# A change to a kernel

A Trainium2 kernel in Tile. Each change is traced through the code before it is run; then its result is given, and at the end why.

## The inputs

From the reference program:

~~~python
D_MODEL = 1024
BATCH = 1
SEQ = 2048
DEPTH = 1
HEAD_DIM = 64
RWKV_HEADS = 4
RWKV_N = 64
RWKV_W = RWKV_HEADS * RWKV_N
RWKV_DECAY_RANK = 64
RWKV_AAA_RANK = 64
RWKV_GATE_RANK = 128
RWKV_LN_EPS = 64e-5
MLSTM_HEADS = 4
MLSTM_DV = 64
MLSTM_DK = 32
MLSTM_W = MLSTM_HEADS * MLSTM_DV
MLSTM_CONV = 4
MLSTM_CHUNK = 64
GATE_SOFTCAP = 15.0
SWA_Q_HEADS = 4
SWA_KV_HEADS = 2
SWA_WINDOW = 128
SWA_W = SWA_Q_HEADS * HEAD_DIM
SWA_KV_W = SWA_KV_HEADS * HEAD_DIM
FOX_HEADS = 4
FOX_W = FOX_HEADS * HEAD_DIM
ATTN_BLOCK = 128
REL_BUCKETS = 32
REL_MAX_DIST = 128
D_FF = 2816
FFN_CONV = 3
NORM_EPS = 1e-6
RWKV_SPLITS = (RWKV_W, RWKV_W, RWKV_W, RWKV_DECAY_RANK, RWKV_AAA_RANK, RWKV_GATE_RANK)
MLSTM_SPLITS = (2 * MLSTM_HEADS * MLSTM_DK, MLSTM_W, MLSTM_W, MLSTM_HEADS, MLSTM_HEADS)
SWA_SPLITS = (SWA_W, SWA_KV_W, SWA_KV_W)
FOX_SPLITS = (FOX_W, FOX_W, FOX_W, FOX_HEADS)
GROUP_SPLITS = (sum(RWKV_SPLITS), sum(MLSTM_SPLITS), sum(SWA_SPLITS), sum(FOX_SPLITS))
~~~

The reference program's inputs, by name, type and shape:

~~~text
x: float32 [1, 2048, 1024]
w_in: float32 [1, 1024, 3084]
w_out: float32 [1, 1024, 1024]
norm_mix_pre: float32 [1, 1024]
norm_mix_post: float32 [1, 1024]
norm_ffn_pre: float32 [1, 1024]
norm_ffn_post: float32 [1, 1024]
rwkv_mu: float32 [1, 1024]
rwkv_w0: float32 [1, 256]
rwkv_w_up: float32 [1, 64, 256]
rwkv_a0: float32 [1, 256]
rwkv_a_up: float32 [1, 64, 256]
rwkv_g_up: float32 [1, 128, 256]
rwkv_k_k: float32 [1, 256]
rwkv_k_a: float32 [1, 256]
rwkv_r_k: float32 [1, 4, 64]
rwkv_ln_w: float32 [1, 256]
rwkv_ln_b: float32 [1, 256]
mlstm_conv_w: float32 [1, 4, 256]
mlstm_conv_b: float32 [1, 256]
mlstm_b_i: float32 [1, 4]
mlstm_b_f: float32 [1, 4]
mlstm_norm: float32 [1, 256]
swa_sinks: float32 [1, 4]
fox_b_f: float32 [1, 4]
rel_bias: float32 [32, 4]
ffn_w_up: float32 [1, 1024, 5632]
ffn_conv_w: float32 [1, 3, 2816]
ffn_conv_b: float32 [1, 2816]
ffn_w_down: float32 [1, 2816, 1024]
~~~

## The kernel

This version passes the check below. Parts that the changes do not touch are left out, as marked.

~~~python
import math
from contextlib import ExitStack
import numpy as np
import concourse.bass as bass
import concourse.tile as tile
from concourse import mybir
F32 = mybir.dt.float32
F16 = mybir.dt.float16
BF16 = mybir.dt.bfloat16
F32R = mybir.dt.float32r
I32 = mybir.dt.int32
AF = mybir.ActivationFunctionType
ALU = mybir.AluOpType
AX = mybir.AxisListType
PSUM = bass.MemoryType.PSUM
DRAM = bass.MemoryType.DRAM
RMAX = bass.bass_isa.ReduceOp.max
T, D, P, C, KT = 2048, 1024, 128, 512, 8
NC = T // C
NSUB = C // P
DFF, NF = 2816, 22
W = 256
# ... lines 23 to 32 left out
def _constants():
# ... lines 34 to 61 left out
    for g, ks in groups.items():
        g0 = at
        for k in ks:
# ... lines 65 to 67 left out
            parts.append(v)
# ... lines 69 to 73 left out
for _n, _w in (("mu", 8), ("w0", 2), ("a0", 2), ("k_k", 2), ("k_a", 2), ("r_k", 2), ("cw", 8), ("cb", 2),
               ("g1", 8), ("g2", 8), ("fw", 66), ("fb", 22)):
# ... lines 76 to 84 left out
def _layout(inp):
    a = {k: np.asarray(v) for k, v in inp.items()}
    d = {}
    d["x"] = a["x"].reshape(T, D)
    w = a["w_in"].reshape(KT, P, 3084).transpose(1, 0, 2)
# ... lines 90 to 99 left out
    wo = a["w_out"].reshape(KT, P, D).transpose(1, 0, 2)
    d["w_o"] = np.stack([np.ascontiguousarray(wo[:, :, :512]).reshape(P, -1), np.ascontiguousarray(wo[:, :, 512:]).reshape(P, -1)])
    up = a["ffn_w_up"].reshape(2, 4, P, 2, NF, P).transpose(4, 2, 3, 0, 1, 5)[:, :, ::-1]
    d["w_up"] = np.ascontiguousarray(up).reshape(NF, P, KT * 2 * P)
# ... lines 104 to 107 left out
    fw = a["ffn_conv_w"].reshape(3, NF, P).transpose(2, 1, 0).reshape(P, 66)
    d["pcol"] = np.concatenate([col(a["rwkv_mu"]), col(a["rwkv_w0"]), col(a["rwkv_a0"]), col(a["rwkv_k_k"]), col(a["rwkv_k_a"]),
                                col(a["rwkv_r_k"]), cw, col(a["mlstm_conv_b"]), col(a["norm_mix_pre"]), col(a["norm_ffn_pre"]),
                                fw, col(a["ffn_conv_b"])], 1)
# ... lines 112 to 117 left out
    return {k: np.ascontiguousarray(v) for k, v in d.items()}
class Trunk:
    def __init__(self, tc, A, out, ctx, phases=None):
        self.tc, self.nc, self.A, self.out, self.ctx = tc, tc.nc, A, out, ctx
        self.phases = phases or ("1", "2", "N")
        self.twice = False
    def pool(self, ctx, name, bufs=1, space=None, side=None):
        kw = {} if space is None else {"space": space}
        if side is not None:
            kw["side"] = side
        if space != DRAM:
            kw["reuse_waits"] = "tile"
        return ctx.enter_context(self.tc.tile_pool(name=name, bufs=bufs, **kw))
    def setup(self):
        nc, ctx, A = self.nc, self.ctx, self.A
        nc.scalar.add_instruction(mybir.InstLoadActFuncSet(name=nc.get_next_instruction_name(), ins=[], outs=[], act_func_set_id=6))
        cst = self.cst = self.pool(ctx, "cst")
        self.small = self.pool(ctx, "small", bufs=2)
        self.dram = self.pool(ctx, "dram", space=DRAM)
# ... lines 137 to 139 left out
        self.pc = {k: pc[:, lo:hi] for k, (lo, hi) in _PCOL.items()}
        pr = self.prt = cst.tile([P, _NPR], F32, name="pr")
        for k, (lo, hi) in _PROW.items():
# ... lines 143 to 163 left out
        by = lambda p, n: [[d.tile([p, C], F32, name=f"{n}{h}{c}") for c in range(NC)] for h in range(4)]
# ... lines 165 to 167 left out
        self.vS = d.tile([T, 256], F16, name="vS")
        self.vF = d.tile([T, 512], F16, name="vF")
# ... lines 170 to 192 left out
    def split_w(self, pool, tag, srcs, n, ug, bufs=None):
# ... lines 194 to 197 left out
        for i, s in enumerate(srcs):
# ... lines 199 to 201 left out
            pieces.append(st)
# ... lines 203 to 212 left out
        hi = pool.tile([P, n], F16, name="hi_" + tag, **kw)
        lo = pool.tile([P, n], F16, name="lo_" + tag, **kw)
        for i, st in enumerate(pieces):
            sl = slice(i * w, i * w + w)
            if self.twice and len(srcs) > 1:
# ... lines 218 to 221 left out
        v8 = lambda t: t.rearrange("p (k n) -> p k n", k=KT)
        return v8(hi), v8(lo), uo
    def gemm_cm(self, ps, w, u, n0=0, nn=P, step=C):
# ... lines 225 to 227 left out
        for t in range(0, C, step):
            sl = slice(t, t + step)
            for k in range(KT):
                nc.tensor.matmul(ps[:, sl], lhsT=hi[:, k, n0:n0 + nn], rhs=uh[:, k, sl], start=k == 0, stop=False)
                nc.tensor.matmul(ps[:, sl], lhsT=hi[:, k, n0:n0 + nn], rhs=ul[:, k, sl], start=False, stop=False)
                nc.tensor.matmul(ps[:, sl], lhsT=lo[:, k, n0:n0 + nn], rhs=uh[:, k, sl], start=False, stop=k == KT - 1)
    def gemm_tm(self, ps, u, sl, w, n0, nn):
# ... lines 235 to 237 left out
        for k in range(KT):
            nc.tensor.matmul(ps, lhsT=uh[:, k, sl], rhs=hi[:, k, n0:n0 + nn], start=k == 0, stop=False)
            nc.tensor.matmul(ps, lhsT=uh[:, k, sl], rhs=lo[:, k, n0:n0 + nn], start=False, stop=False)
            nc.tensor.matmul(ps, lhsT=ul[:, k, sl], rhs=hi[:, k, n0:n0 + nn], start=False, stop=k == KT - 1)
# ... lines 242 to 251 left out
    def norm_u(self, pool, x, n, grow, U, i, h=None, bufs=1):
        nc = self.nc
        if h is None:
            h = pool.tile([P, 2, D], F16, name="hl", tag="hl", bufs=bufs)
# ... lines 256 to 278 left out
    def stage1(self):
        nc = self.nc
        cu, cr, cf = self.cu, self.cr_, self.cf
        up = self.pool(cu, "u", side="right")
        sw = self.pool(cu, "small_w", bufs=2, side="right")
        U = self.U = [up.tile([P, 2, KT, C], F16, name=f"U{c}") for c in range(NC)]
# ... lines 285 to 287 left out
        with ExitStack() as cx:
            self.stage = self.pool(cx, "st", bufs=2, side="right")
            self.wp = self.pool(cx, "w", side="right")
            self.rin = self.pool(cx, "rin", bufs=2, side="right")
            self.psg = self.pool(cx, "psg", bufs=3, space=PSUM, side="right")
            xp = self.pool(cx, "x", side="right")
            sx = self.pool(cx, "small_x", bufs=2, side="right")
            grow = self.gain_row(xp, 0)
            w = {}
            def unorm(c):
                self.small = sx
                for i in range(NSUB):
                    x, h = None, None
                    if c < NC - 1:
                        slot = lambda n, k: U[n].rearrange("p s k c -> p (s k c)")[:, k * 2 * D:(k + 1) * 2 * D]
                        x, h = (slot(3, i), slot(2, i)) if c < NC - 2 else (slot(3, i % 2), slot(3, 2 + i % 2))
# ... lines 304 to 313 left out
            for c in range(NC):
                if c < NC - 1:
# ... lines 316 to 321 left out
                if c == NC - 1:
                    cx.close()
                self.rwkv_units(c)
        self.fillers(cf)
    def rwkv_pools(self, ctx):
# ... lines 327 to 329 left out
        self.psa = self.pool(ctx, "ps_ra", bufs=2, space=PSUM)
        self.psb = self.pool(ctx, "ps_rb", bufs=2, space=PSUM)
# ... lines 332 to 366 left out
        ps = self.psg.tile([P, C], F32, name="psg")
        self.gemm_cm(ps, w[j], self.uv[c], step=C)
# ... lines 369 to 388 left out
        self.small = self.sr
# ... lines 390 to 393 left out
    def rwkv_unit(self, c, hp, half):
        nc, cr, ident = self.nc, self.cr, self.ident
        r0 = c * C + half * W
        hs = slice(hp * P, (hp + 1) * P)
# ... lines 398 to 411 left out
        ps = bank()
        nc.tensor.matmul(ps[:, 0:W], lhsT=self.wau[0:64, hs], rhs=wd[0:64], start=True, stop=True)
# ... lines 414 to 423 left out
        ps = bank()
        nc.tensor.matmul(ps[:, 0:W], lhsT=self.wau[64:128, hs], rhs=wd[64:128], start=True, stop=True)
# ... lines 426 to 431 left out
        ps = bank()
# ... lines 433 to 458 left out
        for i in range(2):
            sl = slice(i * P, (i + 1) * P)
            nc.tensor.matmul(psG[:, sl], lhsT=sg[:, sl], rhs=self.gup[:, hs], start=True, stop=True)
# ... lines 462 to 471 left out
        nc.gpsimd.tensor_tensor(out=bi, in0=bi, in1=self.pr["ln_b"][:, hs].unsqueeze(1).to_broadcast([P, 2, P]), op=ALU.add)
# ... lines 473 to 479 left out
        ps = bank()
# ... lines 481 to 495 left out
        ps = bank()
# ... lines 497 to 504 left out
        B = cr.tile([32, 16, 16], F32, name="B")
# ... lines 506 to 531 left out
        ps = bank2()
# ... lines 533 to 536 left out
        ps = bank2()
# ... lines 538 to 542 left out
        ps = bank2()
# ... lines 544 to 615 left out
        nc.gpsimd.tensor_tensor(out=Yi, in0=Yi, in1=self.pr["ln_w"][:, hs].unsqueeze(1).to_broadcast([P, 2, P]), op=ALU.mult)
        nc.vector.tensor_tensor(out=Y4, in0=Y4, in1=bon, op=ALU.add)
        nc.vector.tensor_tensor(out=Yi, in0=Yi, in1=gt, op=ALU.mult)
        nc.sync.dma_start(out=self.y[r0:r0 + W, hs].rearrange("(i p) d -> p i d", p=P), in_=Yi)
    def fillers(self, ctx):
        nc = self.nc
        fp = self.stage = self.pool(ctx, "f", side="right")
        self.twice = True
        self.small = self.pool(ctx, "small_f", bufs=2, side="right")
        psf = self.pool(ctx, "ps_f", bufs=2, space=PSUM, side="right")
        cm_ = ExitStack()
        fb = self.pool(cm_, "fb", side="right")
        mnorm = self.row(fb, "mnorm")
        zs = lambda: fp.tile([P, C], F32, name="zs", tag="zs", bufs=4)
        def cm(j, fn, cs=range(NC), w=None):
            w = w or self.split_w(fp, "fm", [self.A["w_cm"][j]], 1024, self.ug[:, 0:1], bufs=2)
            for c in cs:
                ps = psf.tile([P, C], F32, name="psf")
# ... lines 634 to 636 left out
        def tm(srcs, n, fn, cs=range(NC), w=None):
            w = w or self.split_w(fb, "fv", srcs, n * KT, self.ug[:, 0:1], bufs=1)
            for c in cs:
                for i2 in range(2):
                    ps = psf.tile([P, C], F32, name="psf")
# ... lines 642 to 644 left out
                    t0 = c * NSUB + 2 * i2
# ... lines 646 to 672 left out
        def fk(n):
# ... lines 674 to 703 left out
        def vparts(dst, sc, pv, n, rs, un):
            z = fp.tile([P, 2, n // 64, 2, 64], F16, name="zp", tag="zs", bufs=4)
            v = pv[:, :, 0:n].rearrange("p i (h d) -> p i h d", d=64)
            for i in range(2):
                nc.scalar.activation(out=z[:, i, :, 0], in_=v[:, i], func=AF.Copy, scale=2.0 ** -20)
                nc.vector.scalar_tensor_tensor(out=z[:, i, :, 1], in0=v[:, i], scalar=2.0 ** -20, in1=z[:, i, :, 0], op0=ALU.mult, op1=ALU.subtract)
            nc.vector.tensor_scalar(out=sc, in0=un, scalar1=2.0 ** 20, scalar2=None, op0=ALU.mult)
            nc.sync.dma_start(out=rows(dst, rs), in_=z.rearrange("p i h n d -> p i (h n d)"))
        def vf(t0, rs, pv, un):
            vparts(self.vF, self.vsc[:, 1:2], pv, 256, rs, un)
        def vg(t0, rs, pv, un):
            vparts(self.vS, self.vsc[:, 0:1], pv, P, rs, un)
            nc.vector.scalar_tensor_tensor(out=self.gt12[:, t0:t0 + 2], in0=pv[:, :, P:P + 12], scalar=un, in1=self.pr["b12"].unsqueeze(1).to_broadcast([P, 2, 12]),
                                           op0=ALU.mult, op1=ALU.add)
        def vm(t0, rs, pv, un):
            for i in range(2):
                z = fp.tile([P, 324], F32, name="vm", tag="zs", bufs=4)
                z65 = z[:, 0:260].rearrange("p (h d) -> p h d", d=65)
                nc.gpsimd.memset(z65[:, :, 64:65], 1.0)
                nc.gpsimd.memset(z[:, 260:324], 0.0)
                nc.scalar.activation(out=z65[:, :, 0:64], in_=pv[:, i].rearrange("p (h d) -> p h d", h=4), func=AF.Copy, scale=un)
                nc.sync.dma_start(out=self.vM[(t0 + i) * P:(t0 + i + 1) * P], in_=z)
        def om(t0, rs, pv, un):
            nu = self.small.tile([P, 1], F32, name="nu")
            nc.vector.tensor_scalar(out=nu, in0=un, scalar1=-1.0, scalar2=None, op0=ALU.mult)
            z = zs()
            nc.scalar.activation(out=z, in_=pv.rearrange("p i n -> p (i n)"), func=AF.Exp, scale=nu)
            self.sigm(z)
            zv = z.rearrange("p (i n) -> p i n", i=2)
            nc.gpsimd.tensor_tensor(out=zv, in0=zv, in1=mnorm.unsqueeze(1).to_broadcast([P, 2, 256]), op=ALU.mult)
            nc.sync.dma_start(out=rows(self.oM, rs), in_=zv)
        A = self.A
        two = lambda a: [x for x in a.rearrange("p (a b) -> a p b", a=2)]
        pieces = lambda a, m: [a[:, i * (a.shape[1] // m):(i + 1) * (a.shape[1] // m)] for i in range(m)]
        tm(pieces(A["w_vg"], 2), 140, vg)
        sf = self.small
        self.gates(cm_)
        self.small = sf
        for n in range(3):
            cm(10 + n, plain(self.zS[n], 0.125 if n < 2 else None))
        with ExitStack() as cs:
            self.swa_setup(cs)
            for c in range(NC):
                self.swa_chunk(c)
            self.small = sf
            tm(pieces(A["w_tm"][0], 2), 256, vm)
            cm(8, conv(0))
            tm(pieces(A["w_tm"][1], 2), 256, om)
            cm(9, conv(1))
            self.o_weights(fb)
        self.mlstm_setup(cm_)
        self.mlstm()
        self.small = sf
        tm(pieces(A["w_tm"][2], 2), 256, vf)
        self.cm_ = cm_
        def heads(n):
            self.small = sf
            cm(15 + n, fk(n))
            cm(13 + n, fq(n))
# ... lines 763 to 812 stand in the diff
        nc.vector.scalar_tensor_tensor(out=e, in0=x, scalar=-1.0, in1=x, op0=ALU.mult, op1=ALU.min)
        nc.scalar.activation(out=e, in_=e, func=AF.Exp)
        nc.scalar.activation(out=e, in_=e, func=AF.Ln, bias=1.0)
        ll = pool.tile(list(x.shape), F32, name=name)
        nc.vector.scalar_tensor_tensor(out=ll, in0=x, scalar=0.0, in1=e, op0=ALU.min, op1=ALU.subtract)
        return ll
    def gates_f(self, kp, psp):
        nc = self.nc
        N = 64
        cst = kp.tile([N, P + 64], F32, name="fcst")
        lo, _ = _COFF["ltri"]
        nc.sync.dma_start(out=cst[:, P:], in_=self.A["cst"][0:N, _CGR["G"][0] + lo:_CGR["G"][0] + lo + 64])
        nc.vector.memset(cst[:, 0:P], 1.0)
        lx = self.logsig(kp, self.gt12[:, :, 8:12], "lx")
        L = kp.tile([P, 4, 16], F32, name="fL")
        nc.vector.tensor_copy(out=L, in_=lx.rearrange("p i h -> p h i"))
        ps = psp.tile([P, C], F32, name="psf", tag="psx")
        nc.tensor.transpose(ps[0:N, 0:P], L.rearrange("p h i -> p (h i)"), self.ident)
        x = kp.tile([N, 2, P], F32, name="fx")
        nc.vector.tensor_copy(out=x[:, 0], in_=ps[0:N, 0:P])
        nc.vector.tensor_tensor_scan(x[:, 1], cst[:, 0:P], x[:, 0], 0.0, ALU.mult, ALU.add)
        xb = x[:, 1]
        ps = psp.tile([P, C], F32, name="psf", tag="psx")
        nc.tensor.matmul(ps[0:N, 0:1], lhsT=cst[:, P:], rhs=xb[:, P - 1:P], start=True, stop=True)
        mp = kp.tile([N, 1], F32, name="fmp")
        nc.vector.tensor_copy(out=mp, in_=ps[0:N, 0:1])
        nc.vector.tensor_scalar(out=xb, in0=xb, scalar1=mp, scalar2=None, op0=ALU.add)
        xh = kp.tile([N, 2, P], F32R, name="fxh")
        nc.vector.tensor_copy(out=xh[:, 0], in_=xb)
        nc.vector.tensor_tensor(out=xh[:, 1], in0=xb, in1=xh[:, 0].bitcast(F32), op=ALU.subtract)
        mo = kp.tile([2, C], F32, name="mone")
        nc.vector.memset(mo, -1.0)
        for h in range(4):
            for c in range(NC):
                nc.scalar.dma_start(out=self.kB[h][c][64:66], in_=mo)
        for n in range(2):
            for h in range(4):
                for c in range(NC):
                    i = 16 * h + NSUB * c
                    nc.sync.dma_start(out=self.kB[h][c][66 + n].rearrange("(i t) -> i t", t=P), in_=xh[i:i + NSUB, n].bitcast(F32))
    def gates_m(self, kp, tp, psp):
        nc = self.nc
        self.consts(kp, "M")
        self.consts(tp, "G")
        g = self.gt12
        N = 64
        e = tp.tile([P, 16, 8], F32, name="ge")
        nc.scalar.activation(out=e, in_=g[:, :, 0:8], func=AF.Exp, scale=2.0 / 15.0)
        nc.vector.tensor_scalar(out=e, in0=e, scalar1=1.0, scalar2=None, op0=ALU.add)
        nc.vector.reciprocal(out=e, in_=e)
        nc.vector.tensor_scalar(out=e, in0=e, scalar1=-30.0, scalar2=15.0, op0=ALU.mult, op1=ALU.add)
        lf = self.logsig(tp, e[:, :, 4:8], "lf")
        L3 = tp.tile([P, 2, 4, 16], F32, name="L3")
        for n, s in enumerate((e[:, :, 0:4], lf)):
            nc.vector.tensor_copy(out=L3[:, n], in_=s.rearrange("p i h -> p h i"))
        ps = psp.tile([P, C], F32, name="psm", tag="psx")
# ... lines 869 to 879 left out
        ps = psp.tile([P, C], F32, name="psm", tag="psx")
# ... lines 881 to 890 left out
        ps = psp.tile([P, C], F32, name="psm", tag="psx")
# ... lines 892 to 904 left out
        ps = psp.tile([P, C], F32, name="psm", tag="psx")
# ... lines 906 to 915 left out
        for n, s in enumerate((a, X[:, 3])):
# ... lines 917 to 919 left out
            self.bc2.append(t)
# ... lines 921 to 924 left out
    def gates(self, ctx):
        self.psx = self.pool(ctx, "ps_x", bufs=2, space=PSUM, side="right")
        kp = self.pool(ctx, "mkeep", side="right")
        self.sm = self.small = self.pool(ctx, "small_m", bufs=2, side="right")
        with ExitStack() as ct:
            tp = self.pool(ct, "g_tmp", side="right")
# ... lines 931 to 933 left out
    def mlstm_setup(self, ctx):
        self.mw = self.pool(ctx, "mw", side="right")
        self.Cs = self.mw.tile([P, 4, 65], F32, name="Cn", bufs=2)
        self.nc.vector.memset(self.Cs, 0.0)
    def mlstm(self):
        f = self.mlstm_front(0)
        for t in range(NC * NSUB):
            g = self.mlstm_front(t + 1) if t + 1 < NC * NSUB else None
# ... lines 942 to 944 left out
        nc, wk, psm, ident = self.nc, self.mw, self.psx, self.ident
# ... lines 946 to 956 left out
        ps = psm.tile([P, C], F32, name="psm", tag="psx")
# ... lines 958 to 972 left out
        nc, wk, psm, small = self.nc, self.mw, self.psx, self.sm
        self.small = small
# ... lines 975 to 1022 left out
    def swa_setup(self, ctx):
        nc = self.nc
        self.sw = self.pool(ctx, "sw", side="right")
        self.ss = self.small = self.pool(ctx, "small_s", bufs=2, side="right")
# ... lines 1027 to 1030 left out
    def swa_chunk(self, c):
        nc, wk, pss, small = self.nc, self.sw, self.psx, self.ss
        def front(i):
            t = c * NSUB + i
# ... lines 1035 to 1041 left out
            v2 = wk.tile([P, 2, 2, 64], F16, name="sv2", bufs=4)
            nc.sync.dma_start(out=v2.rearrange("p g n d -> p (g n d)"), in_=self.vS[rs])
            self.sv = self.sv[1:] + [v2]
            L = wk.tile([P, 4, 256], F32, name="swL")
            mx = small.tile([P, 4], F32, name="swm")
            for g in range(2):
                ps = pss.tile([P, C], F32, name="pss", tag="psx")
                gg = slice(64 * g, 64 * g + 64)
                for tb in range(2):
                    h = 2 * g + tb
                    pv = ps[:, tb * 256 + o:tb * 256 + 256]
                    nc.tensor.matmul(pv, lhsT=sq[gg, tb], rhs=kz[gg, o:], start=True, stop=True)
                    nc.vector.tensor_tensor_reduce(out=L[:, h, o:256], in0=pv, in1=self.bias[:, h, o:256], scale=1.0, scalar=self.pr["sink"][:, h:h + 1],
                                                   op0=ALU.add, op1=ALU.max, accum_out=mx[:, h:h + 1])
            dn = small.tile([P, 12], F32, name="swd")
            nm, sm, es = dn[:, 0:4], dn[:, 4:8], dn[:, 8:12]
            nc.vector.tensor_scalar(out=nm, in0=mx, scalar1=-1.0, scalar2=None, op0=ALU.mult)
            for h in range(4):
                nc.scalar.activation(out=L[:, h, o:256], in_=L[:, h, o:256], func=AF.Exp, bias=nm[:, h:h + 1], accum_out=sm[:, h:h + 1])
            nc.vector.tensor_tensor(out=es, in0=self.pr["sink"], in1=nm, op=ALU.add)
            nc.scalar.activation(out=es, in_=es, func=AF.Exp)
            nc.vector.tensor_tensor(out=sm, in0=sm, in1=es, op=ALU.add)
            nc.vector.reciprocal(out=sm, in_=sm)
            nc.vector.tensor_scalar(out=sm, in0=sm, scalar1=self.vsc[:, 0:1], scalar2=2.0 ** -11, op0=ALU.mult, op1=ALU.mult)
            k = (256 - o) // P
            H = wk.tile([P, 4, 2, 2, P], F16, name="swh")
            Hv, Lv = H[:, :, 0:k], L[:, :, o:256].rearrange("p h (k s) -> p h k s", k=k)
            if k == 2:
                f = lambda t: t.rearrange("p h k s -> p (h k) s")
                hv, lv = [H[:, :, :, n].rearrange("p h k s -> p (h k) s") for n in range(2)], f(Lv)
            else:
                hv, lv = [H[:, :, 0, n] for n in range(2)], L[:, :, o:256]
            nc.scalar.activation(out=hv[0], in_=lv, func=AF.Copy, scale=2048.0)
            nc.vector.scalar_tensor_tensor(out=hv[1], in0=lv, scalar=2048.0, in1=hv[0], op0=ALU.mult, op1=ALU.subtract)
            PT = wk.tile([P, 4, 2, 2, P], F16, name="swP")
            if k == 2:
                for n in range(2):
                    nc.sync.dma_start_transpose(out=PT[:, 2 * n:2 * n + 2].rearrange("p h k n q -> p (h k n) q"), in_=H[:, 2 * n:2 * n + 2].rearrange("p h k n s -> p (h k n s)"))
            else:
                for h in range(4):
                    nc.sync.dma_start_transpose(out=PT[:, h, 1], in_=H[:, h, 0].rearrange("p n s -> p (n s)"))
            return PT, sm, self.sv
        def back(i, PT, sm, sv):
            js = (1,) if c == 0 and i == 0 else (0, 1)
            ps = pss.tile([P, C], F32, name="pss", tag="psx")
            for h in range(4):
                for j in js:
                    for n in range(2):
                        nc.tensor.matmul(ps[:, h * P:(h + 1) * P], lhsT=PT[:, h, j, n], rhs=sv[j][:, h // 2].rearrange("p n d -> p (n d)"),
                                         start=j == js[0] and n == 0, stop=j == 1 and n == 1)
            pv = ps.rearrange("p (h n d) -> p h n d", h=4, n=2)
            yo = wk.tile([P, 4, 64], F32, name="yswa")
            nc.scalar.copy(out=yo, in_=pv[:, :, 0])
            nc.vector.tensor_tensor(out=yo, in0=pv[:, :, 1], in1=yo, op=ALU.add)
            nc.gpsimd.tensor_tensor(out=yo, in0=yo, in1=sm.unsqueeze(2).to_broadcast([P, 4, 64]), op=ALU.mult)
            t = c * NSUB + i
            nc.sync.dma_start(out=self.y[t * P:(t + 1) * P, 512:768], in_=yo.rearrange("p h d -> p (h d)"))
        f = front(0)
        for i in range(NSUB):
# ... lines 1101 to 1111 stand in the diff
        with ExitStack() as cg:
            gp = self.pool(cg, "fg")
            fn = gp.tile([P, P], F32, name="fneg")
            lo, hi = _COFF["fneg"]
            nc.sync.dma_start(out=fn, in_=self.A["cst"][:, _CGR["G"][0] + lo:_CGR["G"][0] + hi])
            self.fmask = self.fk.tile([P, 2, P], BF16, name="fmask")
            nc.vector.tensor_scalar(out=self.fmask[:, 0], in0=fn, scalar1=-1.0, scalar2=None, op0=ALU.mult)
            nc.vector.tensor_copy(out=self.fmask[:, 1], in_=self.ident)
        self.V2 = self.fk.tile([P, NC * NSUB, 4, 129], F16, name="FV")
        nc.gpsimd.memset(self.V2[:, :, :, 128:129], 1.0)
        for c in range(NC):
            cs, ts = slice(c * C, (c + 1) * C), slice(c * NSUB, (c + 1) * NSUB)
            for h in range(4):
                nc.scalar.dma_start(out=self.V2[:, ts, h, 0:128], in_=self.vF[cs, h * P:(h + 1) * P].rearrange("(i p) d -> p i d", p=P))
        self.ln2k = self.fk.tile([P, 1], F32, name="ln2k")
        nc.vector.memset(self.ln2k, math.log(2048.0))
        self.QB = [self.fk.tile([68, C], F32R, name=f"QB{n}") for n in range(3)]
        for q in self.QB:
            nc.gpsimd.memset(q[64:68].bitcast(F32), 1.0)
        self.loads = 0
    def fox_load(self, hp, c):
        nc, wk = self.nc, self.fw
        qa, qb = wk.tile([P, C], F32R, name="qa", bufs=2), self.QB[self.loads % 3]
        self.loads += 1
        nc.scalar.dma_start(out=qa.bitcast(F32), in_=self.qF[hp][c][:, :])
        nc.scalar.dma_start(out=qb[0:64].bitcast(F32), in_=self.qF[hp][c][0:64])
        nc.gpsimd.memset(qb[64:66].bitcast(F32), 0.0)
        K = []
        for b in range(c + 1):
            ka, kb = wk.tile([P, C], F32R, name="ka", bufs=self.fbufs[0]), wk.tile([68, C], F32R, name="kb", bufs=self.fbufs[0])
            nc.scalar.dma_start(out=ka.bitcast(F32), in_=self.kA[hp][b][:, :])
# ... lines 1143 to 1157 stand in the diff
                    nc.tensor.matmul(ps[:, n - P:n], lhsT=self.fmask[:, 1], rhs=self.fmask[:, 0], start=False, stop=True)
                nc.vector.tensor_reduce(out=mx[:, i, b:b + 1], in_=ps[:, :n], axis=AX.X, op=ALU.min)
                if b < c or i < NSUB - 1:
                    yield
        mr = small.tile([P, 2, NSUB], F32R, name="fmr", bufs=3)
        if c > 0:
            mn = small.tile([P, NSUB], F32, name="fmn", bufs=3)
            nc.vector.tensor_reduce(out=mn, in_=mx[:, :, 0:c + 1], axis=AX.X, op=ALU.min)
        else:
# ... lines 1167 to 1179 stand in the diff
        ns, lag = 4 * (c + 1), 2
# ... lines 1181 to 1187 stand in the diff
                nc.tensor.matmul(ps[:, o:o + P], lhsT=self.fmask[:, 0], rhs=self.fmask[:, 1], start=False, stop=True)
            e = wk.tile([P, C], F32, name="fP", bufs=self.fbufs[1])
            nc.scalar.activation(out=e[:, o:], in_=ps[:, o:], func=AF.Exp, scale=-1.0, bias=self.ln2k)
            h = hs[s] = wk.tile([P, 2, C], F16, name="fhl", bufs=self.fbufs[2])
            nc.scalar.copy(out=h[:, 0, o:], in_=e[:, o:])
            eng = nc.gpsimd if s % 3 == 1 else nc.vector
            eng.tensor_tensor(out=h[:, 1, o:], in0=e[:, o:], in1=h[:, 0, o:], op=ALU.subtract)
        def pv(s):
            h = hs.pop(s)
            for i in range(max(0, s - 4 * c), NSUB):
                for n in range(2):
                    nc.tensor.matmul(po[i // 2][:, i % 2 * 129:i % 2 * 129 + 129], lhsT=h[:, n, i * P:(i + 1) * P], rhs=self.V2[:, s, hp],
                                     start=s == 0 and n == 0 and i % 2 == 0, stop=s == 4 * c + i and n == 1 and i % 2 == 1)
            for m in range(2):
                if s == 4 * c + 2 * m + 1:
                    out(m)
        def out(m):
            v = po[m][:, 0:258].rearrange("p (i d) -> p i d", i=2)
            rd = small.tile([P, 2], F32, name="frd", bufs=4)
            nc.vector.reciprocal(out=rd.unsqueeze(2), in_=v[:, :, 128:129])
            nc.vector.tensor_scalar(out=rd, in0=rd, scalar1=self.vsc[:, 1:2], scalar2=None, op0=ALU.mult)
            yo = wk.tile([P, 2, 64], F32, name="yfox", bufs=4)
            nc.scalar.copy(out=yo, in_=v[:, :, 0:64])
            nc.vector.tensor_tensor(out=yo, in0=v[:, :, 64:128], in1=yo, op=ALU.add)
            nc.vector.tensor_tensor(out=yo, in0=yo, in1=rd.unsqueeze(2).to_broadcast([P, 2, 64]), op=ALU.mult)
            r = c * C + m * W
            self.mark = nc.scalar.dma_start(out=self.y[r:r + W, 768 + hp * 64:768 + hp * 64 + 64].rearrange("(i p) d -> p i d", p=P), in_=yo)
        for s in range(ns + lag):
            if s < ns:
                num(s)
            if s >= lag:
                pv(s - lag)
            yield
    def fox(self, n, first=False):
        if first:
            self.item = next(self.fox_items)
            for _ in self.fox_front(*self.item):
                pass
        for _ in range(n):
            it, self.item = self.item, next(self.fox_items, None)
            back = self.fox_back(*it, self.ops)
            front, due = None, 0.0
            if self.item is not None:
                front, ratio = self.fox_front(*self.item), (self.item[1] + 1) / (it[1] + 0.75)
            for _ in back:
                due += ratio if front is not None else 0.0
                while front is not None and due >= 1.0:
                    due -= 1.0
                    if next(front, self) is self:
                        front = None
            for _ in front or ():
# ... lines 1239 to 1245 stand in the diff
        self.row(wp, "post1")
        self.grow2 = self.gain_row(wp, 1)
        self.Wo = []
        for n in range(2):
            t = wp.tile([P, 2, KT, C], F16, name=f"Wo{n}")
            with self.tc.issue_after(self.mark.ins):
                for k in range(KT):
# ... lines 1253 to 1264 stand in the diff
        for n in range(2):
            a = self.A["w_o"][n].rearrange("p (a b) -> a p b", a=8)
            m = self.small.tile([P, 9], F32, name="wm9")
            for i in range(8):
                st = sp.tile([P, C], F32, name="wso")
                nc.sync.dma_start(out=st, in_=a[i])
                nc.vector.tensor_reduce(out=m[:, i:i + 1], in_=st, axis=AX.X, op=ALU.max, apply_absolute_value=True)
            nc.vector.tensor_reduce(out=m[:, 8:9], in_=m[:, 0:8], axis=AX.X, op=ALU.max)
            mm = self.small.tile([P, 1], F32, name="wmm")
            nc.gpsimd.partition_all_reduce(mm, m[:, 8:9], P, RMAX)
            un, sc = self.pow2(mm, 14)
            nc.vector.tensor_copy(out=self.uo[:, n:n + 1], in_=un)
            nc.vector.tensor_copy(out=self.uo[:, 2 + n:3 + n], in_=sc)
            for i in range(8):
                st = sp.tile([P, C], F32, name="wso")
                nc.sync.dma_start(out=st, in_=a[i])
                h = sp.tile([P, 2, C], F16, name="hl_wo")
                nc.scalar.activation(out=h[:, 0], in_=st, func=AF.Copy, scale=self.uo[:, 2 + n:3 + n])
                nc.vector.scalar_tensor_tensor(out=h[:, 1], in0=st, scalar=self.uo[:, 2 + n:3 + n], in1=h[:, 0], op0=ALU.mult, op1=ALU.subtract)
                nc.sync.dma_start(out=self.wO[n, :, :, i], in_=h)
    def o_front(self, t):
        nc, wk, small = self.nc, self.ow, self.so
        self.small = small
        y = wk.tile([P, D], F32, name="y", bufs=2)
        nc.sync.dma_start(out=y, in_=self.y[t * P:(t + 1) * P])
        m = small.tile([P, 1], F32, name="ym")
        nc.vector.tensor_reduce(out=m, in_=y, axis=AX.X, op=ALU.max, apply_absolute_value=True)
        un, sc = self.pow2(m, 14)
        yt = wk.tile([P, 2, KT, P], F16, name="yt", bufs=2)
        self.split_t(y, sc, wk.tile([P, 2, D], F16, name="hl", tag="hl", bufs=2), yt)
        t1 = small.tile([P, 4], F32, name="ot1", bufs=3)
        for n in range(2):
            nc.vector.tensor_tensor(out=t1[:, n:n + 1], in0=self.Wo[n][2], in1=un, op=ALU.mult)
        return yt, t1
    def o_back(self, t, f, nt):
        nc, wk, small = self.nc, self.ow, self.so
        yt, t1 = f
        r = slice(t * P, (t + 1) * P)
        x = wk.tile([P, D], F32, name="xr")
        nc.scalar.dma_start(out=x, in_=self.A["x"][r])
        o = wk.tile([P, D], F32, name="o", bufs=1)
        ss = small.tile([P, 3], F32, name="oss")
        for n in range(2):
            ns = slice(n * C, (n + 1) * C)
            ps = self.pso2.tile([P, C], F32, name="psg2")
            for m in range(0, C, 256):
                self.gemm_tm(ps[:, m:m + 256], (yt[:, 0], yt[:, 1]), slice(0, P), self.Wo[n], m, 256)
            nc.scalar.activation(out=o[:, ns], in_=ps, func=AF.Copy, scale=t1[:, n:n + 1])
            nc.scalar.activation(out=ps, in_=o[:, ns], func=AF.Square, accum_out=ss[:, n:n + 1])
        nxt = None if nt is None else self.o_front(nt)
        nc.vector.tensor_tensor(out=ss[:, 2:3], in0=ss[:, 0:1], in1=ss[:, 1:2], op=ALU.add)
        self.rsqrt(t1[:, 2:3], ss[:, 2:3], 1.0 / D, EPS)
        nc.vector.scalar_tensor_tensor(out=o, in0=o, scalar=t1[:, 2:3], in1=self.pr["post1"], op0=ALU.mult, op1=ALU.mult)
        nc.gpsimd.tensor_tensor(out=x, in0=x, in1=o, op=ALU.add)
        nc.scalar.dma_start(out=self.x2[r], in_=x)
        self.norm_u(wk, x, 1, self.grow2, self.U2[t // NSUB], t % NSUB, bufs=2)
        return nxt
    def combine(self, p, buf, T):
        nc = self.nc
        B = [self.U2[2 * p + c][:, :, 4 * k:4 * k + 4] for c in range(2) for k in range(2)]
        for k in range(4):
            for t in range(0, C, W):
                ts = slice(t, t + W)
                x = buf(2 * k + t // W)
                for n, o in enumerate((0, 2, 1, 3)):
                    nc.gpsimd.tensor_tensor(out=x[:, o], in0=B[n][:, 0, k, ts], in1=B[n][:, 1, k, ts], op=ALU.add)
                for o, a, b in ((0, 1, 0), (1, 3, 1), (3, 3, 0), (2, 2, 3)):
                    nc.vector.tensor_tensor(out=x[:, o], in0=x[:, a], in1=x[:, b], op=ALU.subtract)
                nc.scalar.copy(out=T[:, :, 0, k, ts], in_=x)
                nc.vector.tensor_tensor(out=T[:, :, 1, k, ts], in0=x, in1=T[:, :, 0, k, ts], op=ALU.subtract)
    def stage_n(self):
        nc = self.nc
        self.fD = self.dram.tile([NF, P, T], F32, name="fD")
        with ExitStack() as ctx:
            self.small = self.sn
# ... lines 1340 to 1342 left out
            self.psw = self.pool(ctx, "ps_w", bufs=2, space=PSUM)
            tp = self.pool(ctx, "t1_n", side="right")
# ... lines 1345 to 1348 left out
            self.Tc.append(tp.tile([P, 4, 2, 4, C], F16, name="T1"))
            for j in range(2):
                mark = self.ffn_up(0, j, W[j])
            self.combine(1, lambda n: self.U2[1][:, n % 2, 0:4].rearrange("p k t -> p (k t)").bitcast(F32).rearrange("p (o t) -> p o t", o=4), self.Tc[1])
# ... lines 1353 to 1366 left out
        self.cb.close()
        self.c2.close()
        self.ffn_down()
    def up_weights(self, j):
# ... lines 1371 to 1373 left out
        m = self.sn.tile([P, 3], F32, name="wm")
# ... lines 1375 to 1386 left out
    def up_split(self, w, mark):
        nc = self.nc
        R, S, m = w
        self.small = self.sn
        with ExitStack() as c:
# ... lines 1392 to 1395 left out
        W = self.wp.tile([P, 2, 7, C], F16, name="Wup")
# ... lines 1397 to 1400 left out
    def ffn_up(self, p, j, w):
        nc, wk = self.nc, self.wk
        W, un = w
        B, Tc = self.U2[2 * p:2 * p + 2], self.Tc[p]
        fw = lambda n: self.pc["fw"][:, 3 * j + n:3 * j + n + 1]
        bank = lambda n: self.psw.tile([P, C], F32, name=f"ps{n}")
        rhs = {"B11": lambda b, k: B[0][:, b, k], "B21": lambda b, k: B[0][:, b, 4 + k], "B22": lambda b, k: B[1][:, b, 4 + k]}
        rhs.update({f"T{t}": lambda b, k, o=o: Tc[:, o, b, k] for o, t in enumerate((1, 3, 4, 2))})
# ... lines 1409 to 1438 left out
        if p == 0:
            self.tails[j] = self.sn.tile([P, 2], F32, name="tail", bufs=3)
# ... lines 1441 to 1443 left out
        nc.scalar.activation(out=t, in_=gb[:, 2:], func=AF.Identity, scale=fw(2), bias=self.pc["fb"][:, j:j + 1])
        nc.vector.scalar_tensor_tensor(out=t, in0=gb[:, 1:2 * C + 1], scalar=fw(1), in1=t, op0=ALU.mult, op1=ALU.add)
        nc.vector.scalar_tensor_tensor(out=t, in0=gb[:, 0:2 * C], scalar=fw(0), in1=t, op0=ALU.mult, op1=ALU.add)
# ... lines 1447 to 1451 left out
    def f_scale(self, p, mark):
        nc, small = self.nc, self.sn
        self.small = small
# ... lines 1455 to 1460 left out
        with self.tc.issue_after(mark.ins):
# ... lines 1462 to 1465 left out
            nc.vector.tensor_scalar(out=self.sf[:, 2 * p:2 * p + 2, 0], in0=un[:, 0:2], scalar1=self.sd[:, 0:1], scalar2=None, op0=ALU.mult)
            nc.vector.tensor_copy(out=self.sf[:, 2 * p:2 * p + 2, 1], in_=sc[:, 0:2])
    def ffn_down(self):
        nc = self.nc
        with ExitStack() as ctx:
            wa = self.pool(ctx, "wa_d")
            Wd = [None] * 3 + [wa.tile([P, 2, D], F16, name=f"Wd{j}") for j in range(3, 19)]
            s0 = self.pool(ctx, "s0_d")
            early = [s0.tile([P, D], F32, name="wdr0"), s0.tile([P, 2, C], F32, name="fr0"), s0.tile([P, 3, 2, C], F16, name="f0")]
# ... lines 1475 to 1478 left out
            ps_ = self.pool(ctx, "ps_d", bufs=8, space=PSUM)
            sd, sf = self.sd, self.sf
            Wd = [wb.tile([P, 2, D], F16, name=f"Wd{j}") for j in range(3)] + Wd[3:] + [wb.tile([P, 2, D], F16, name=f"Wd{j}") for j in range(19, NF)]
# ... lines 1482 to 1487 left out
            def values(c, j):
# ... lines 1489 to 1491 left out
                f = early[2][:, j] if e else fp.tile([P, 2, C], F16, name="f", bufs=NF + 5)
                nc.scalar.activation(out=f[:, 0], in_=r, func=AF.Copy, scale=sf[:, c, 1:2])
                nc.vector.scalar_tensor_tensor(out=f[:, 1], in0=r, scalar=sf[:, c, 1:2], in1=f[:, 0], op0=ALU.mult, op1=ALU.subtract)
# ... lines 1495 to 1499 left out
            def out(c, i, ps):
# ... lines 1501 to 1504 left out
                nc.scalar.activation(out=o[:, 0:C], in_=ps[0], func=AF.Copy, scale=sf[:, c, 0:1])
                nc.vector.tensor_scalar(out=o[:, C:], in0=ps[1], scalar1=sf[:, c, 0:1], scalar2=None, op0=ALU.mult)
# ... lines 1507 to 1512 left out
                (nc.vector if c == NC - 1 and i == NSUB - 1 else nc.gpsimd).tensor_tensor(out=x, in0=x, in1=o, op=ALU.add)
                nc.sync.dma_start(out=self.out[r], in_=x)
            bank = lambda: ps_.tile([P, C], F32, name="psd")
            ps = [[bank() for n in range(2)] for i in range(NSUB)]
            for j in range(NF):
# ... lines 1518 to 1521 left out
                for i in range(NSUB):
# ... lines 1523 to 1526 left out
            for c in range(1, NC):
                F = [values(c, j) for j in range(NF)]
                for i in range(NSUB):
# ... lines 1530 to 1534 left out
    def run(self):
        self.cu, self.cr_, self.cf, self.c2, self.cb = (ExitStack() for n in range(5))
# ... lines 1537 to 1544 left out
def kernel(**inputs):
# ... lines 1546 to 1551 left out
    with tile.TileContext(nc, schedule_with_timeline_sim=True) as tc, ExitStack() as ctx:
# ... lines 1553 to 1555 left out
~~~

## The check

Each version is built for the chip and then run in the instruction-level simulator with its race detector on. The run must end, and the outputs must be finite and agree with the reference within bounds. A version can fail by a data race, a semaphore race, a deadlock, NaN or inf, wrong values, a read of memory that it has not written, or a refusal by the build. The simulator fills memory that was never written with NaN and refuses most reads of bytes that still belong to an earlier tile. Tile gives a tile its slot at its first write; tiles of one tag take their slots in the order in which the code first writes them, while other ready work may be reordered; a deadlock over slots is found when the kernel is built.

## Change 1, to the kernel above

~~~diff
--- before.py
+++ after.py
@@ -763,50 +763,43 @@
         heads(0)
         self.fill_heads = heads
     def stage2(self):
-        with ExitStack() as ck, ExitStack() as co:
+        with ExitStack() as co:
             self.cr_.close()
-            self.fk = self.pool(ck, "fk")
-            items = [[(h, c) for h in hs] for c, hs in ((0, (0, 1)), (1, (0, 1)), (0, (2, 3)), (1, (2, 3)), (2, range(4)), (3, range(4)))]
-            with ExitStack() as cf:
-                self.fox_pools(cf, 5, 3, 5, 2)
+            keep = self.pool(self.ctx, "keep_n")
+            self.sn = self.pool(self.ctx, "small_n", bufs=4)
+            with ExitStack() as ck:
+                self.fk = self.pool(ck, "fk")
+                items = [(h, c) for c, hs in ((0, (0, 1)), (1, (0, 1)), (0, (2, 3)), (1, (2, 3)), (2, range(4)), (3, range(4))) for h in hs]
+                self.fox_pools(ck, 6, 4, 6)
                 self.fox_setup()
-                self.fox_items = iter(items[0] + items[1] + items[2])
+                self.fox_items = iter(items)
                 self.fox(3, True)
                 self.fill_heads(1)
+                self.twice = False
+                self.cm_.close()
+                self.cf.close()
+                self.cu.close()
+                self.psfs.append(self.pool(ck, "ps_a1", bufs=2, space=PSUM))
+                self.u2p = self.pool(self.c2, "u2", side="right")
+                self.o_setup(co)
                 self.fox(3)
-            self.twice = False
-            self.cm_.close()
-            self.cf.close()
-            self.cu.close()
-            with ExitStack() as cf:
-                self.fox_pools(cf, 8, 4, 6, 4)
-                self.u2p = self.pool(self.c2, "u2", side="right")
-                self.fox_items = iter([i for l in items[3:] for i in l])
-                self.fox(1, True)
-                self.o_setup(co)
-                self.fox(1)
-                for c in range(1, NC):
-                    if c > 1:
-                        self.fox(4)
-                    if c <= 2:
-                        self.o_tiles(c - 1)
-            ck.close()
-            keep = self.pool(self.ctx, "keep_n")
+                self.o_tiles(0)
+                self.fox(2)
+                self.o_tiles(1)
+                self.fox(4)
+                self.o_tiles(2)
+                self.fox(4)
             self.row(keep, "post2")
             self.mF = keep.tile([P, NC, NF], F32, name="mF")
             self.mD = keep.tile([P, NF], F32, name="mD")
             self.sd = keep.tile([P, 2], F32, name="sd")
             self.sf = keep.tile([P, NC, 2], F32, name="sf")
-            self.sn = self.pool(self.ctx, "small_n", bufs=4)
             u2b = self.pool(self.cb, "u2b")
-            for c in range(2, NC):
-                self.U2[c] = u2b.tile([P, 2, KT, C], F16, name=f"V{c}")
+            self.U2[NC - 1] = u2b.tile([P, 2, KT, C], F16, name="V3")
             self.Tc = [u2b.tile([P, 4, 2, 4, C], F16, name="T0")]
             self.tails = {}
-            for c in range(2, NC):
-                self.o_tiles(c)
-                if c == 2:
-                    self.combine(0, lambda n: self.ow.tile([P, 4, W], F32, name="xs"), self.Tc[0])
+            self.o_tiles(NC - 1)
+            self.combine(0, lambda n: self.ow.tile([P, 4, W], F32, name="xs"), self.Tc[0])
     def logsig(self, pool, x, name):
         nc = self.nc
         e = pool.tile(list(x.shape), F32, name=name + "e")
@@ -1101,11 +1094,11 @@
             g = front(i + 1) if i + 1 < NSUB else None
             back(i, *f)
             f = g
-    def fox_pools(self, ctx, nk, npe, nh, nps):
+    def fox_pools(self, ctx, nk, npe, nh):
         self.fw = self.pool(ctx, "fw", bufs=2)
         self.sf = self.small = self.pool(ctx, "small_a", bufs=2)
         self.pso = self.pool(ctx, "ps_o", bufs=2, space=PSUM)
-        self.psf = self.pool(ctx, "ps_a", bufs=nps, space=PSUM)
+        self.psfs, self.turn = [self.pool(ctx, "ps_a", bufs=2, space=PSUM)], 0
         self.fbufs = nk, npe, nh
     def fox_setup(self):
         nc = self.nc
@@ -1143,15 +1136,18 @@
             nc.scalar.dma_start(out=kb.bitcast(F32), in_=self.kB[hp][b][:, :])
             K.append((ka, kb))
         return qa, qb, K
+    def fox_bank(self):
+        self.turn += 1
+        return self.psfs[self.turn % len(self.psfs)].tile([P, C], F32, name="psf")
     def fox_front(self, hp, c):
-        nc, small, psf = self.nc, self.sf, self.psf
+        nc, small = self.nc, self.sf
         qa, qb, K = self.ops = self.fox_load(hp, c)
         mx = small.tile([P, NSUB, 4], F32, name="fmx", bufs=3)
         for i in range(NSUB):
             isl = slice(i * P, (i + 1) * P)
             for b in range(c + 1):
                 n = C if b < c else (i + 1) * P
-                ps = psf.tile([P, C], F32, name="psf")
+                ps = self.fox_bank()
                 nc.tensor.matmul(ps[:, :n], lhsT=qa[:, isl], rhs=K[b][0][:, :n], start=True, stop=False)
                 nc.tensor.matmul(ps[:, :n], lhsT=qb[:, isl], rhs=K[b][1][:, :n], start=False, stop=b < c)
                 if b == c:
@@ -1167,13 +1163,13 @@
             mn = mx[:, :, 0]
         nc.vector.tensor_copy(out=mr[:, 0], in_=mn)
         nc.vector.tensor_tensor(out=mr[:, 1], in0=mn, in1=mr[:, 0].bitcast(F32), op=ALU.subtract)
-        ps = psf.tile([P, C], F32, name="psf")
+        ps = self.fox_bank()
         for i in range(NSUB):
             nc.tensor.matmul(ps[64:66, i * P:(i + 1) * P], lhsT=mr[:, :, i].bitcast(F32), rhs=self.ident, start=True, stop=True)
         nc.scalar.copy(out=qb[64:66], in_=ps[64:66])
         yield
     def fox_back(self, hp, c, ops):
-        nc, wk, small, psf = self.nc, self.fw, self.sf, self.psf
+        nc, wk, small = self.nc, self.fw, self.sf
         qa, qb, K = ops
         po = [self.pso.tile([P, C], F32, name="pso") for n in range(2)]
         hs = {}
@@ -1181,7 +1177,7 @@
         def num(s):
             b, ks = s // NSUB, slice(s % NSUB * P, s % NSUB * P + P)
             o = max(0, s - 4 * c) * P
-            ps = psf.tile([P, C], F32, name="psf")
+            ps = self.fox_bank()
             nc.tensor.matmul(ps[:, o:], lhsT=K[b][0][:, ks], rhs=qa[:, o:], start=True, stop=False)
             nc.tensor.matmul(ps[:, o:], lhsT=K[b][1][:, ks], rhs=qb[:, o:], start=False, stop=b < c)
             if b == c:
@@ -1239,7 +1235,7 @@
                 pass
     def o_setup(self, ctx):
         nc = self.nc
-        self.U2 = [self.u2p.tile([P, 2, KT, C], F16, name=f"V{c}") for c in range(2)] + [None] * (NC - 2)
+        self.U2 = [self.u2p.tile([P, 2, KT, C], F16, name=f"V{c}") for c in range(NC - 1)] + [None]
         self.so = self.small = self.pool(ctx, "small_o", bufs=2, side="right")
         wp = self.pool(ctx, "wo", side="right")
         self.pso2 = self.pool(ctx, "ps_g", bufs=2, space=PSUM, side="right")
@@ -1253,12 +1249,10 @@
                     nc.sync.dma_start(out=t[:, :, k], in_=self.wO[n, :, :, k])
             self.Wo.append((t[:, 0], t[:, 1], self.uo[:, n:n + 1]))
         self.ow = self.pool(ctx, "ow", bufs=1, side="right")
-        self.of = None
     def o_tiles(self, c):
-        if c == 0:
-            self.of = self.o_front(0)
+        of = self.o_front(c * NSUB)
         for t in range(c * NSUB, (c + 1) * NSUB):
-            self.of = self.o_back(t, self.of, t + 1 if t + 1 < NC * NSUB else None)
+            of = self.o_back(t, of, t + 1 if t + 1 < (c + 1) * NSUB else None)
     def o_weights(self, sp):
         nc = self.nc
         self.wO = self.dram.tile([2, P, 2, KT, C], F16, name="wO")
~~~

### Trace

1. Hunks, in order.
 - `stage2`: `keep` and `small_n` open before `fk`. One item list and one `fox_pools(ck, 6, 4, 6)` replace two. `cm_`, `cf` and `cu` close after `fill_heads(1)`. Pool `ps_a1` (2 PSUM banks) opens next, then `u2` and `o_setup`. `o_tiles` calls are interleaved with `fox(3)`, `fox(2)`, `fox(4)`, `fox(4)`. `u2b` now holds only V3 and T0, and `combine(0)` runs after the last `o_tiles`.
 - `fox_pools`: `ps_a` has 2 banks and sits in the list `psfs`, with a counter `turn`.
 - `fox_bank`: alternates over `psfs`; `fox_front` and `fox_back` use it.
 - `o_setup`: V0 to V2 are in `u2`, and `self.of` is gone.
 - `o_tiles`: the prefetch stops at the chunk's end.

2. Item order. The list is (0,0),(1,0),(0,1),(1,1),(2,0),(3,0),(2,1),(3,1), then four items with c=2 and four with c=3, 16 in all. `fox(3, True)` finishes items 0 to 2 and runs the front of item 3, which is (1,1). That needs heads 0 and 1 only, which `heads(0)` wrote. Item 4 is head 2; its front starts in the next `fox(3)`, after `fill_heads(1)`. Does `o_tiles(0)` read unwritten `y` columns? Items 0 to 5 contain all four heads of c=0, so rows 0 to 511 are complete. `fox(2)` completes (2,1),(3,1) before `o_tiles(1)`; the two `fox(4)` calls complete c=2 and c=3. With `t + 1 < (c + 1) * NSUB`, `o_back` never fronts a row of the next chunk, so no tile of `y` is loaded ahead of its producer in code. Closed by that condition.

3. State carried across calls. `back = self.fox_back(*it, self.ops)` binds the operands before the next front replaces `self.ops`; item 3's operands survive `o_setup`, which does not touch `ops`. `self.mark` is set by `out(m)` in item 0, before `o_setup` reads it. `self.sf` is the small pool while fox runs and becomes `keep.tile` only after the `with ... as ck` block. `self.small` is changed by `o_front`, but the fox generators use `self.sf`. QB rotates by `self.loads % 3`, with at most two items live.

4. PSUM banks. During the first `fox(3, True)`: `ps_o` 2, `ps_a` 2, `ps_f` 2, `ps_x` 2, total 8. `ps_f` and `ps_x` go with `cf` and `cm_`; then `ps_a1` 2 and `ps_g` 2 come in, again 8. The Trainium skill's PSUM page gives 8 banks per partition, and [P, 512] F32 is exactly one bank. It fits.

5. Slots of `ka` and `kb`: `nk` was 8 for c=3, and is now 6. Item 12 holds 4 and the front of item 13 wants 4 more. Is there a cycle? The ratio is 4/3.75 = 1.067, so one front step follows each back step. Code order is num(0), f(0,0), num(1), f(0,1), num(2), f(0,2), num(3), f(0,3), num(4) and so on. `ka`[2] of item 13 needs a slot, first freed by item 12's K[0] after num(3), which stands later in code than f(0,2). With one PSUM tag, num(3)'s bank would have to follow f(0,2)'s first write, which waits for `ka`[2]: a cycle.

6. `fox_bank` decides it. `self.turn % len(self.psfs)` with two pools gives num(0) pool A, f(0,0) B, num(1) A, f(0,1) B, num(2) A, f(0,2) B, num(3) A. The blocked f(0,2) holds up only B. num(3) is ready in A, its predecessors' banks being freed by the exp, so K[0] is released and `ka`[2], `kb`[2] load. f(0,3) in B needs K[1], released after num(7); num(4) to num(7) all fall in A, because due reaches a double step only near step 15 (15 × 0.067 = 1). No cycle. Items 13→14 and 14→15 repeat this.

7. Transition 11→12: 3 held, 4 wanted, ratio 4/2.75 = 1.4545. Due after steps 1, 2, 3 is 1.45, 1.91, 2.36, so step 3 takes two front steps. Order and pools: num(0) A, f(0,0) B, num(1) A, f(0,1) B, num(2) A, f(0,2) B, f(0,3) A, num(3) B. f(0,3) waits for the seventh slot, freed by num(3). num(3) is in B behind f(0,2), whose K[2] has the sixth slot. So num(3) runs, the slot frees, f(0,3) runs. Had num(3) been in A it would deadlock; it is not. c=2→c=2 needs exactly 6; c=1→c=2 needs 5.

8. Does the single-pool stretch block? While `psfs` has one entry, items reach only c=1, so at most 4 `ka` are live of 6. No front is slot-blocked there. The blocked scalar DMA in step 6 does not hold the exps of num(3): ready work may be ordered ahead of an instruction without a slot.

9. Other rings. `fP` 4, `fhl` 6 and lag 2 equal the old second setting. `fhl` is written by `num(s)` and read by `pv(s)` two steps later, 3 live. `ps_o` takes two tiles per item and both are read in `out` before the next item's `pv(0)` needs them.

10. V and T tiles. `norm_u` writes `self.U2[t // NSUB]`; V0 to V2 exist from `o_setup`, and V3 is made before `o_tiles(NC - 1)`. `combine(0, ...)` reads U2[0] and U2[1], written long before, with `xs` from `ow`, still open in `co`. `stage_n` reads all four by list, so their pool does not matter.

11. Pool nesting. Left: `keep`, `small_n`, `fk`, `fw`, `small_a`, `ps_o`, `ps_a`, `ps_a1`; `ck` unwinds in reverse and `u2b` follows. Right: `cm_`, `cf`, `cu` are gone before `u2` and `co` open, and `co` closes before `c2`. Consistent.

12. Space in the second part, bytes per partition.
 - `fk`: 16512+6144+512+32 = 23200.
 - `fw`: `qa` 4096, `ka` 12288, `kb` 12288, `fP` 8192, `fhl` 12288, `yfox` 2048 = 51200.
 - `u2`: 49152.
 - `wo`: 32768, plus 4096 for `post1` and a gain row taken as 4096 = 40960.
 - `ow`: 8192+8192+8192+4096+4096+4096 = 36864.
 - `keep`: about 4608.
 
 The sum is 205984. The SBUF page gives about 208 KiB usable, leaving about 6,800 for `cst` and the small pools. The `cst` rows (`pc`, `ident`, gates) come to some 2 KB. This is tight, and the sizes of `cst` and `gain_row` are left out. The first part grows by 8 KiB in `fw` plus about 4.5 KiB, against right-hand pools whose widths are partly unprinted; that total cannot be formed.

13. Weighing. The riskiest change is six `ka` slots under eight wanted, closed by `self.turn % len(self.psfs)`, which keeps the releasing num tiles out of the blocked front's tag. Data order and PSUM close as well. What remains is a possible refusal for SBUF space, unproven from the printed lines. The forecast is a pass.

Verdict before the run: it passes the check (chance of passing: 75 in 100).

### Result

The version passed the check.

## Why change 1 passed

A near version produced NaN or inf:

~~~text
NonfiniteError: ybuf_92 has 16384 nan elements, 12.5%
~~~

From that version to this one:

~~~diff
--- before.py
+++ after.py
@@ -1250,10 +1250,8 @@
             self.Wo.append((t[:, 0], t[:, 1], self.uo[:, n:n + 1]))
         self.ow = self.pool(ctx, "ow", bufs=1, side="right")
-        self.of = None
     def o_tiles(self, c):
-        if c == 0:
-            self.of = self.o_front(0)
+        of = self.o_front(c * NSUB)
         for t in range(c * NSUB, (c + 1) * NSUB):
-            self.of = self.o_back(t, self.of, t + 1 if t + 1 < NC * NSUB else None)
+            of = self.o_back(t, of, t + 1 if t + 1 < (c + 1) * NSUB else None)
     def o_weights(self, sp):
         nc = self.nc
~~~

The easiest place to break was the `y` read moved ahead of its producers. `o_front` loads all 1024 columns of a row block, and `o_tiles(0)` now runs after items 0 to 5. Those items finish chunk 0 for four heads but chunk 1 only for heads 0 and 1; (2,1) and (3,1) come in the following `fox(2)`.

In the near version the last `o_back` of chunk 0, t = 3, still calls `o_front(4)`, which reads rows 512 to 639 before heads 2 and 3 are written there. Two heads of 64 columns by 128 rows are 16384 elements, and 16384 of 128 × 1024 = 131072 is 12.5%, the message's figures; that `ybuf_92` holds this load of `y` is likely, since the name is not printed.

Here `t + 1 < (c + 1) * NSUB` stops the prefetch at the chunk's end and `of = self.o_front(c * NSUB)` starts the next chunk after its own items. The rule is Tile's, and the near version shows it: a read is ordered after writes already traced, not after writes still to come. The kernel before change 1 kept the cross-chunk prefetch safe by running all of chunk c's items before `self.o_tiles(c - 1)`.

Slots hold as well: `self.psfs[self.turn % len(self.psfs)]` keeps the releasing num tile out of the blocked front's pool.

On a chip. No chip run of this version is shown, and a pass in the simulator leaves that open.

The trace in hindsight. The forecast was right. Step 2 decided it: it set the items finished before each `o_tiles` against the rows that `o_front` loads and named the new bound. Steps 5 to 7 counted the `ka` slots and bank turns correctly. Step 8 rests partly on the scheduler letting ready exps go past a blocked load. Step 12 rests on a guess for the left-out `gain_row` and on `cst` sizes not printed; the pass settles that both parts fit SBUF and that the build finds no slot cycle.

To carry over. When a consumer loop is moved between producer calls, list what each prefetch reads at the loop's last trip and check that every producer of those rows and columns has already been written in the code.
